# A change to a kernel

A Trainium2 kernel in raw Bass. Each change is traced through the code before it is run; then its result is given, and at the end why.

## The inputs

From the reference program:

~~~python
D_MODEL = 1024
BATCH = 1
SEQ = 512
DEPTH = 1
HEAD_DIM = 64
ROPE_THETA = 10000.0
RMS_EPS = 1e-6
NEG_INF = -1e30
Q_BLOCK = 64
A_HEADS = 8
IDX_HEADS = 8
IDX_DIM = 32
DSA_TOPK_MAX = 256
B_HEADS = 8
B_KV_HEADS = 2
B_GROUP = B_HEADS // B_KV_HEADS
CMP_LEN = 32
CMP_STRIDE = 16
CMP_HIDDEN = 128
SLC_LEN = 64
SLC_TOPN = 16
WINDOW = 512
N_GROUPS = 4
EXPERTS_PER_GROUP = 8
N_EXPERTS = N_GROUPS * EXPERTS_PER_GROUP
TOP_K_INNER = 2
D_EXPERT = 256
MOE_BLOCK = 256
IN_SPLITS = (A_HEADS * HEAD_DIM, HEAD_DIM, HEAD_DIM, IDX_HEADS * IDX_DIM, IDX_DIM, IDX_HEADS,
             B_HEADS * HEAD_DIM, 6 * B_KV_HEADS * HEAD_DIM, 3 * B_HEADS, D_MODEL, D_MODEL)
IN_WIDTH = sum(IN_SPLITS)
SPLIT_POINTS = tuple(int(v) for v in np.cumsum(IN_SPLITS)[:-1])
N_HEADS = 8
QK_NOPE_DIM = 128
QK_ROPE_DIM = 64
V_HEAD_DIM = 128
Q_LORA_RANK = 3 * D_MODEL // 8
KV_LORA_RANK = D_MODEL // 4
Q_BLOCK_2 = 128
CONV_CHANNELS = D_MODEL
CONV_WIDTH = 31
D_FF = 4 * D_MODEL
N_BRANCHES = 2
def setup_inputs(seed=0):
    out = dict(first_inputs(seed))
    for name, value in second_inputs(seed + 1).items():
        if name != "x":
            out[name + "_2"] = value
    for name, value in third_inputs(seed + 2).items():
        if name != "x":
            out[name + "_3"] = value
    return out
def setup_inputs(seed=0):
    import zlib
    import numpy as np
    out = dict(_drawn_inputs(seed))
    spreads = {}
    factors = {'b_group': 8.0, 'fox_bf_3': 4.84}
    for name, (base, spread) in spreads.items():
        noise = np.random.default_rng([zlib.crc32(name.encode()), seed]).standard_normal(out[name].shape)
        drawn = base * np.exp(spread * noise) if base else spread * noise
        out[name] = jnp.asarray(drawn.astype(out[name].dtype))
    for name, factor in factors.items():
        out[name] = (out[name] * factor).astype(out[name].dtype)
    return out
~~~

## The kernel

This version passes the check below. Parts that the changes do not touch are left out, as marked.

~~~python
from collections import deque
from contextlib import ExitStack
import numpy as np
import concourse.bass as bass
from concourse import mybir
ALU = mybir.AluOpType
ACT = mybir.ActivationFunctionType
F32 = mybir.dt.float32
F32R = mybir.dt.float32r
U32 = mybir.dt.uint32
I32 = mybir.dt.int32
AX = mybir.AxisListType.X
P = 128
L = 512
D = 1024
# ... lines 16 to 89 left out
        self.go, self.own, self.ends, self.name = engine, own, ends, name
        self.passed, self.last, self.tile = {}, None, 0
    def wait_ge(self, sem, val):
        if val and self.passed.get(sem, 0) < val:
            self.passed[sem] = val
            self.go.wait_ge(sem, val)
    def inc(self, signal, key=None, by=1):
        signal.n += by
        if key is not None:
            assert signal.at.get(key, signal.n) == signal.n, key
            signal.at[key] = signal.n
        self.last = (signal.sem, signal.n)
        return signal.sem, by
# ... lines 103 to 108 left out
        self.slot, self.pieces, self.before, self.freed, self.also = slot, pieces, before, None, []
class Norm:
    def __init__(self, tag, K, n, acc, ring, root, bank):
        self.tag, self.K, self.n, self.acc, self.ring, self.root, self.bank = tag, K, n, acc, ring, root, bank
    def square(self, k):
        return self.acc if k == 0 else self.ring[(k - 1) % len(self.ring)]
def build(nc, a, out):
    with ExitStack() as ctx:
# ... lines 117 to 119 left out
        def signal(name):
            s = Signal(ctx.enter_context(nc.semaphore(name)))
            signals.append(s)
# ... lines 123 to 127 left out
        def at(name, off, shape, dt=F32):
            return nc.alloc_sbuf_tensor_at(name, shape, dt, offset=RBASE + off)
        NSLOT = 4
        slots = [at(f"w{i}", 16 * KB * i, [P, 4096]) for i in range(NSLOT)]
        slots += [at(f"w{4 + i}", o, [P, 2048]) for i, o in enumerate((0, 8 * KB, 80 * KB, 80 * KB + 38400))]
        slots += [at(f"w{8 + i}", o, [P, n]) for i, (o, n) in enumerate(
# ... lines 134 to 136 left out
        pair = [(at(f"ws{i}h", o * KB, [P, 1024], F32R), at(f"ws{i}l", (o + 4) * KB, [P, 1024], F32R))
                for i, o in enumerate((48, 56, 160))]
        ps = [ctx.enter_context(nc.psum_tensor(f"ps{i}", [P, 512], F32)) for i in range(8)]
        tm = [sb(f"t{i}", [P, 512]) for i in range(8)]
# ... lines 141 to 162 left out
        mm, tp = signal("s_mm"), signal("s_tp")
        ev, hi, own_a = signal("s_ev"), signal("s_hi"), signal("s_act")
        dv, lo, own_v = signal("s_dv"), signal("s_lo"), signal("s_dve")
        pl = signal("s_pl")
# ... lines 167 to 174 left out
        in_cw, in_g3, out_x = signal("s_cw"), signal("s_g3"), signal("s_out")
# ... lines 176 to 180 left out
        ident, ones = C("ident"), C("ones")
        sw64, sw32 = C("swap64"), C("swap32")
        def vcol(name, k):
            return vec[:, VCOL[name] + k:VCOL[name] + k + 1]
# ... lines 185 to 188 left out
        def slab(slot, pieces):
            slabs.append(Slab(slot, pieces, in_slot.get(slot)))
            in_slot[slot] = len(slabs) - 1
            return len(slabs) - 1
        def columns(slot, w, cols, K=8):
            n = sum(m for _, m in cols)
            pieces, off = [], 0
            for c0, m in cols:
                pieces.append((slots[slot][:, 0:K * n].rearrange("p (k n) -> p k n", k=K)[:, :, off:off + m],
# ... lines 198 to 200 left out
            return s, slots[slot][:, 0:K * n].rearrange("p (k n) -> p k n", k=K)
# ... lines 202 to 204 left out
        def tile(s, v, K, ring=(0, 1, 2)):
            b = ring[next_pair[0] % len(ring)]
            next_pair[0] += 1
            tiles.append((s, v, K, b, in_pair.get(b)))
            in_pair[b] = len(tiles) - 1
        def stream(slot, w, cols, K=8, ring=(0, 1, 2)):
            s, v = columns(slot, w, cols, K)
            first = len(tiles)
            for c in range(0, sum(m for _, m in cols), P):
                tile(s, v[:, :, c:min(c + P, v.shape[2])], K, ring)
            slabs[s].freed = (lo, ("lo", len(tiles) - 1))
            return list(range(first, len(tiles)))
        def pair_of(t):
            K, n = tiles[t][2], tiles[t][1].shape[2]
            return [b[:, 0:K * n].rearrange("p (k n) -> p k n", k=K) for b in pair[tiles[t][3]]]
        def act_hi(e, upto):
            while e.tile <= min(upto, e.tile_end):
# ... lines 222 to 227 left out
        def dve_lo(e, upto):
            while e.tile <= min(upto, e.tile_end):
# ... lines 230 to 239 left out
        def pe_tile(e, t, bank, src, arrived=None):
            e.wait_ge(*lo(("lo", t)))
            p, K = pair_of(t), tiles[t][2]
            for k in range(K):
# ... lines 244 to 248 left out
                i = e.go.matmul(bank, p[1][:, k, :], high, start=False, stop=k == K - 1)
            i.then_inc(*e.inc(mm, ("tile", t)))
        def products(e, bank, pairs, key):
            n = len(pairs)
            for j, (lt, rt) in enumerate(pairs):
                i = e.go.matmul(bank, lt, rt, start=j == 0, stop=j == n - 1)
            i.then_inc(*e.inc(mm, key))
        def idle_products(e, bank, n):
            o = CCOL["cm"][0]
            for _ in range(n):
                e.go.matmul(bank[:], ident, con[:, o:o + 512], start=True, stop=True)
        def products_at(e, items, key):
            for dst, lt, rt in items:
                i = e.go.matmul(dst, lt, rt, start=True, stop=True)
            i.then_inc(*e.inc(mm, key))
        def pair_at(name, off):
            return (at(name + "_hi", off * KB, [P, 8, 512], F32R), at(name + "_lo", (off + 16) * KB, [P, 8, 512], F32R))
        def turns(e, items, key):
            for dst, src in items:
                k = src.shape[0]
                i = e.go.transpose(dst, src, ident[0:k, 0:k])
# ... lines 270 to 274 left out
        def dve_fold(e, N, k):
            e.wait_ge(*ev((N.tag, "sq", k)))
            if k > 1:
                e.wait_ge(*dv((N.tag, "add", k - 1)))
            e.go.tensor_tensor(N.acc[:], N.acc[:], N.square(k)[:], ALU.add).then_inc(*e.inc(dv, (N.tag, "add", k)))
        def pe_sum(e, N):
            e.wait_ge(*dv((N.tag, "add", N.K - 1)))
            products_at(e, [(N.bank[:, i:i + 1], N.acc[:, P * i:P * i + P], ones[:, 0:1]) for i in range(NT)], (N.tag, "sum"))
        def pe_sum_most(e, N):
            e.wait_ge(*dv((N.tag, "add", N.K - 2)))
            for i in range(NT):
                e.go.matmul(N.bank[:, i:i + 1], N.acc[:, P * i:P * i + P], ones[:, 0:1], start=i == 0, stop=False, skip_group_check=True)
        def pe_sum_last(e, N):
            e.wait_ge(*ev((N.tag, "sq", N.K - 1)))
            s = N.square(N.K - 1)
            for i in range(NT):
                m = e.go.matmul(N.bank[:, i:i + 1], s[:, P * i:P * i + P], ones[:, 0:1], start=False, stop=True, skip_group_check=True)
            m.then_inc(*e.inc(mm, (N.tag, "sum")))
        def act_root(e, N):
            e.wait_ge(*mm((N.tag, "sum")))
            e.wait_ge(*dv("eps"))
            e.go.activation(N.root, N.bank[:, 0:NT], ACT.Sqrt, bias=eps, scale=1.0 / N.n).then_inc(*e.inc(ev, (N.tag, "root")))
# ... lines 297 to 309 stand in the diff
                m = e.go.matmul(N.bank[:, P * i:P * i + P], s, s, start=k == 0 and i == 0, stop=k == N.K - 1 and i == NT - 1)
            m.then_inc(*e.inc(mm, (N.tag, "gram", k)))
        def dve_diagonal(e, N):
            def four(v):
                return v.rearrange("p (i n) -> p i n", i=NT)
            e.wait_ge(*mm((N.tag, "gram", N.K - 1)))
            every = bass.AP(tensor=ident.tensor, offset=ident.offset, ap=[ident.ap[0], [0, NT], *ident.ap[1:]])
            e.go.tensor_tensor(four(N.acc[:]), four(N.bank[:]), every, ALU.mult).then_inc(*e.inc(own_v))
            e.wait_ge(*e.last)
            e.go.tensor_reduce(N.root, four(N.acc[:]), AX, ALU.add).then_inc(*e.inc(dv, (N.tag, "sum")))
        def act_root_of(e, N):
            e.wait_ge(*dv((N.tag, "sum")))
            e.go.activation(N.root, N.root, ACT.Sqrt, bias=eps, scale=1.0 / N.n).then_inc(*e.inc(ev, (N.tag, "root")))
        def dve_row(e, N):
            e.wait_ge(*mm((N.tag, "row")))
# ... lines 325 to 416 left out
        nth = {g: r for r, g in enumerate(turned_)}
# ... lines 418 to 425 left out
        def p1_ahead(g):
            if g < G_VSL:
                return min(g + 1, split_t[6])
            return max([t for g_, t in split_t.items() if g_ <= g], default=-1) + 2
# ... lines 430 to 441 left out
        def p1_sp(e):
# ... lines 443 to 450 left out
            e.go.dma_start(posi1, bass.AP(tensor=src.tensor, offset=src.offset, ap=[[0, P], [1, 512]])
                           ).then_inc(*e.inc(in_pos, 1, 16))
        def p1_act(e):
# ... lines 454 to 463 left out
            for g in range(NG):
# ... lines 465 to 476 left out
                elif kind in ("rope", "both"):
                    f = -0.125 if g < 4 or kind == "both" else 1.0
                    r = nth[g]
                    e.go.activation(dst, b[:], ACT.Copy, scale=f).then_inc(*e.inc(own_a))
                    e.wait_ge(*dv(("sw", r - 3) if r >= 3 else ("h1", 7)))
                    for q in range(4):
                        to, of = 32 * q, 32 * (q ^ 1)
                        e.go.activation(ps[5 + r % 3][to:to + 32, :], b[of:of + 32, :], ACT.Copy, scale=f if q % 2 else -f
# ... lines 485 to 493 left out
                if g == G_VC:
                    for which, (raw, gr) in enumerate(((kcr, G_KC), (vcr, G_VC))):
# ... lines 496 to 506 left out
        def p1_dve(e):
# ... lines 508 to 512 left out
            for k in range(1, 8):
                dve_fold(e, n1, k)
# ... lines 515 to 517 left out
            for k in range(8):
                e.go.scalar_tensor_tensor(out=h[:, k, :], in0=x[:, k, :], scalar=vcol("norm_mix", k), in1=n1.bank[:],
# ... lines 520 to 831 left out
        def att1_act(e):
            e.tile_end = gate_t[15]
            e.wait_ge(*dv(("roped", len(turned_) - 1)))
            for t in range(LAST):
                if t < NU:
# ... lines 837 to 841 left out
                    if kind == "c":
                        e.go.activation(sv_of(t), sv_of(t), ACT.Exp, scale=-1.0).then_inc(*e.inc(ev, ("exp", t)))
# ... lines 844 to 861 left out
        def att1_pool(e):
            for t in range(NU):
# ... lines 864 to 869 left out
                e.go.tensor_scalar(p, p, R[:, hh:hh + 1], gate_col(t), ALU.mult, ALU.mult).then_inc(*e.inc(pl, ("scaled", t)))
# ... lines 871 to 973 left out
        def merge_pe(e, M, src, then=None, banks=None, begun=0):
# ... lines 975 to 1038 left out
        def split_act(e, pairs_, src, tag, arrived=None):
# ... lines 1040 to 1105 left out
        def grown(e, k):
            e.go.activation(h[:, k, :], x[:, k, :], ACT.Copy, scale=vcol("norm_ffn", k)).then_inc(*e.inc(ev, ("h2", k)))
        def mixE_dve(e):
# ... lines 1109 to 1119 left out
            for m in range(8):
# ... lines 1121 to 1123 left out
                e.go.tensor_scalar(lw[:, m, :], lw[:, m, :], vcol("norm_ffn", m), None, ALU.mult).then_inc(*e.inc(dv, ("lw", m)))
# ... lines 1125 to 1194 left out
        def route_sp(e):
# ... lines 1196 to 1200 left out
            e.go.dma_start(lb[:, 0:4], bass.AP(tensor=bg.tensor, offset=bg.offset, ap=[[0, P], [1, 4]])).then_inc(*e.inc(in_l, None, 16))
            e.go.dma_start(lb[:, 4:36], bass.AP(tensor=be.tensor, offset=be.offset, ap=[[0, P], [1, 32]])).then_inc(*e.inc(in_l, "l", 16))
# ... lines 1203 to 1207 left out
        def tokens_sp(e):
            e.wait_ge(*dv(("yE", 15)))
            src = a["tokens"]
            e.go.dma_start(tokens, bass.AP(tensor=src.tensor, offset=src.offset, ap=[[0, P], [1, 512]])).then_inc(*e.inc(in_tok, "tok", 16))
        def route_pe(e):
            def row(j):
# ... lines 1214 to 1216 left out
                if j >= 4:
                    e.wait_ge(*ev(("row", *rows_[j - 4])))
# ... lines 1219 to 1238 left out
            def spread_columns(bank, v, key):
                items = []
# ... lines 1241 to 1247 left out
            e.wait_ge(*ev(("row", NT - 1, 1)))
# ... lines 1249 to 1258 left out
        def route_act(e):
# ... lines 1260 to 1263 left out
            e.go.activation(r2, ps[7][:, 0:4], ACT.Sqrt, bias=eps, scale=1.0 / D).then_inc(*e.inc(ev, ("n2", "root")))
            grown(e, 7)
            e.wait_ge(*dv(("n2", "recip")))
            for i in range(NT):
                for c in range(2):
                    e.wait_ge(*tp(("row", i, c)))
                    e.go.activation(rowb[i][:, 512 * c:512 * c + 512], ps[row_nth[i, c] % 4][:], ACT.Copy, scale=r2[:, i:i + 1]
                                    ).then_inc(*e.inc(ev, ("row", i, c)))
                e.wait_ge(*e.last)
                e.go.dma_start(d_h[P * i:P * i + P, :], rowb[i]).then_inc(*e.inc(out_row[i], "row", 16))
# ... lines 1274 to 1487 left out
        def moe_act(e, b0, b1):
            def turned_x(bb):
                for c in range(2):
                    e.wait_ge(*tp(("x", bb, c)))
                    for i in range(2, NT):
                        e.wait_ge(*out_row[i]("row"))
# ... lines 1494 to 1567 left out
        def pos2_sp(e):
            e.wait_ge(*dv(("n2", "recip")))
# ... lines 1570 to 1600 left out
        def back_act(e):
# ... lines 1602 to 1608 left out
            for k in range(8):
                e.wait_ge(*dv(("xm", NMAIN - 1, k)))
                e.go.activation(hpV[0][:, k, :], x[:, k, :], ACT.Copy, scale=gain34[:, k:k + 1]).then_inc(*e.inc(ev, ("hpV", k)))
# ... lines 1612 to 1620 left out
            e.go.activation(roots[1], n4.bank[:, 0:NT], ACT.Copy, scale=1.0 / D).then_inc(*e.inc(ev, "mean4"))
# ... lines 1622 to 1624 left out
        def back_dve(e):
# ... lines 1626 to 1658 left out
            e.go.tensor_tensor(roots[1], r2, roots[0], ALU.mult).then_inc(*e.inc(dv, ("n4", "recip")))
# ... lines 1660 to 1680 left out
        def head_weights(j):
            v = slots[8 + j][:, 0:2304].rearrange("p (k n) -> p k n", k=3)
            pieces = []
            for k in range(3):
                src = a["w_uq_2"][P * k:P * k + P, 768 * j:768 * j + 768].rearrange("p (h d) -> p h d", h=4)
                pieces.append((v[:, k, 0:512].rearrange("p (h d) -> p h d", h=4), src[:, :, 0:128]))
                pieces.append((v[:, k, 512:768].rearrange("p (h d) -> p h d", h=4), src[:, :, 128:192]))
            uq.append((slab(8 + j, pieces), v))
# ... lines 1689 to 1691 left out
        s_kv = slab(2, [(kv_v[:, j], a[w_].rearrange("(k p) c d -> p k (c d)", p=P)) for j, w_ in enumerate(("w_uk_2", "w_uv_2"))])
# ... lines 1693 to 1695 left out
        for t in fill_t[6:]:
            low_on_pool.add(t)
            slabs[tiles[t][0]].freed = (pl, ("lo", t))
        K1 = len(slabs)
        for s in range(K0, K1):
            if slabs[s].before is None:
                slabs[s].also.append(MOE_END)
# ... lines 1703 to 1714 left out
        def p2_pe(e):
# ... lines 1716 to 1730 left out
            def rows34(k):
                if k == 1:
                    pe_spread(e, n4)
                    pe_spread(e, n3)
# ... lines 1735 to 1751 left out
            pe_spread(e, n_q)
            e.wait_ge(*dv(("p2", 1)))
            pe_tile(e, fill_t[1], ps[1][:], hpV)
            pe_spread(e, n_kv)
            e.wait_ge(*dv(("p2", 5)))
            products(e, ps[4][:], [(sw64, tm[7][:])], "swkr")
            for j in range(2, P2_FILL):
                e.wait_ge(*dv(("p2", j)))
                pe_tile(e, fill_t[j], ps[j][:], hpN, (lambda k: pl(("hpN", k))) if j == 2 else None)
        def hpn_u(k):
            return tm[1 + k % 2]
        def p2_act(e):
# ... lines 1764 to 1770 left out
            e.wait_ge(*mm(("n4", "row")))
            e.go.activation(r34[:], n4.bank[:], ACT.Copy).then_inc(*e.inc(ev, "r34"))
            act_hi(e, qk_t[5])
            e.wait_ge(*mm(("n3", "row")))
# ... lines 1775 to 1788 left out
        def fill_act(e, j):
            if j % 2 == 0:
                e.wait_ge(*mm(("tile", fill_t[j])))
                e.wait_ge(*dv(("fill", j - 1)))
                if j == 0:
                    e.wait_ge(*dv(("scaled", 0)))
                e.go.activation(sig_of(j)[:], fill_bank(j)[:], ACT.Tanh, scale=0.5).then_inc(*e.inc(ev, ("fill", j)))
            act_hi(e, fill_t[j] + 2)
        def fill_dve(e, j):
            m = j // 2
            if j < 2:
                e.wait_ge(*mm(("tile", fill_t[j])))
                e.go.tensor_tensor(fill_bank(j)[:], fill_bank(j)[:], r34[:], ALU.mult).then_inc(*e.inc(dv, ("scaled", j)))
            if j != P2_FILL - 1:
                dve_lo(e, fill_t[j] + 2)
            if j % 2:
# ... lines 1805 to 1810 left out
                if j == 1:
                    e.wait_ge(*dv(("scaled", 1)))
# ... lines 1813 to 1822 left out
        def conv_dve(e, n):
            for _ in range(n):
# ... lines 1825 to 1829 left out
                if k == first:
# ... lines 1831 to 1837 left out
                    i = e.go.tensor_scalar(b, u, cw[:, m, k:k + 1], vcol("conv_b_2", m), ALU.mult, ALU.add)
                elif k == first + 1:
                    i = e.go.tensor_scalar(b, u, cw[:, m, k:k + 1], None, ALU.mult)
                elif k < 31:
                    e.wait_ge(*dv(("cv", m, k - 2)))
                    if k == 30:
                        e.wait_ge(*pl(("cvs", m - 1)))
# ... lines 1845 to 1853 left out
        def shared_act(e, m, k):
            e.wait_ge(*dv(("fill", 2 * m + 1)))
            e.wait_ge(*dv("cw"))
            if k:
                last = (m, k - 2) if k > 2 else (m - 1, SHARED - k)
                e.wait_ge(*pl(("cx", *last)))
            e.go.activation(tap_room(k) if k else cv[:, m, :], ureg[:, m % 2, k:k + 512], ACT.Copy, scale=cw[:, m, k:k + 1]
                            ).then_inc(*e.inc(ev, ("cx", m, k)))
        def shared_pool(e, m, k):
            if k:
                e.wait_ge(*ev(("cx", m, k)))
                e.wait_ge(*pl(("cx", m, k - 1)))
                e.go.tensor_tensor(cv[:, m, :], cv[:, m, :], tap_room(k), ALU.add).then_inc(*e.inc(pl, ("cx", m, k)))
        def shared_sum_pool(e, m):
# ... lines 1868 to 1875 stand in the diff
            for k in range(8):
                e.wait_ge(*ev(("hpN", k)))
                e.go.tensor_tensor(hpN[1][:, k, :], hpn_u(k)[:], hpN[0][:, k, :].bitcast(F32), ALU.subtract).then_inc(*e.inc(pl, ("hpN", k)))
        def p2_dve(e):
            def take(g):
                e.wait_ge(*mm(("tile", qk_t[g])))
                e.go.tensor_tensor(qk_dst[g], ps[g][:], r34[:], ALU.mult).then_inc(*e.inc(dv, ("p2", g)))
            def norm(k0, k1):
                for k in range(k0, k1):
                    e.wait_ge(*pl(("hpN", k - 2)))
# ... lines 1886 to 1893 left out
            dve_fold(e, n_q, 1)
            dve_fold(e, n_q, 2)
# ... lines 1896 to 1899 left out
            dve_fold(e, n_kv, 1)
# ... lines 1901 to 1908 left out
            scaled(e, n_q, cq, cq, "q_norm_2", "cq")
            dve_row(e, n_kv)
            scaled(e, n_kv, ckv, ckv, "kv_norm_2", "ckv")
# ... lines 1912 to 1931 left out
        def dealt(t):
            for j, end in enumerate(fill_end):
# ... lines 1934 to 1937 left out
        def fills_at(t):
            return [P2_FILL + j for j, end in enumerate(fill_end) if end == t + 1]
# ... lines 1940 to 1945 left out
        for t in range(STEPS2):
            shared_at[t] = [left.pop(0) for _ in range(2) if left and left[0][0] < inputs]
            for _ in range(taps_at(t)):
                if conv < len(taps2) and taps2[conv][0] < inputs:
                    if taps2[conv][1] == 31 and taps2[conv][0] < 7:
                        done_at.setdefault(t, []).append(taps2[conv][0])
# ... lines 1952 to 1954 left out
        def fill_pe(e, upto):
            while e.fill < upto:
                j, r = P2_FILL + e.fill // 24, e.fill % 24
                if r == 0:
                    e.wait_ge(*(pl if fill_t[j] in low_on_pool else lo)(("lo", fill_t[j])))
# ... lines 1960 to 1995 left out
        def head2_act(e, hh, part):
# ... lines 1997 to 2002 left out
            if part == "qr":
                e.wait_ge(*mm(("s2", 4 * (hh - 3) + 3)))
                e.go.activation(roped_pair(hh), bank[:], ACT.Copy, scale=-SC2).then_inc(*e.inc(own_a))
                e.wait_ge(*(dv(("qr", hh - 2)) if hh else dv("kr")))
                for q in range(4):
                    to, of = 32 * q, 32 * (q ^ 1)
                    e.go.activation(tm[7][to:to + 32, :], bank[of:of + 32, :], ACT.Copy, scale=-SC2 if q % 2 else SC2
                                    ).then_inc(*e.inc(ev if q == 3 else own_a, ("qr", hh) if q == 3 else None))
            elif part == "qn":
                e.wait_ge(*mm(("s2", last)))
                e.go.activation(qn, bank[:], ACT.Copy, scale=-SC2).then_inc(*e.inc(ev, ("qn", hh)))
# ... lines 2014 to 2026 left out
        def att2_pe(e):
# ... lines 2028 to 2040 left out
            for t in range(STEPS2):
# ... lines 2042 to 2059 left out
                if 0 <= t - 2 < NU2:
# ... lines 2061 to 2064 left out
                    e.wait_ge(*pl(("dg2", t - 2)))
                    for j in range(i + 1):
                        r = e.go.transpose(b[:, P * j:P * j + P], s[:, P * j:P * j + P], ident)
# ... lines 2068 to 2079 left out
        def att2_act(e):
            for part in ("qr", "qn", "kn", "vv"):
                head2_act(e, 0, part)
            for t in range(STEPS2):
                ahead = units2[t][0] + 1 if t < NU2 and units2[t][0] < 7 else None
                if t < NU2:
# ... lines 2086 to 2089 left out
                    e.go.activation(s[:, 0:n], ps[t % 2][:, 0:n], ACT.Exp, bias=m[:, 0:1], scale=-1.0, accum_out=m[:, 2:3]
# ... lines 2091 to 2096 left out
                if 0 <= t - 3 < NU2 and units2[t - 3][1] == 0:
                    hh = units2[t - 3][0]
                    e.wait_ge(*mm(("o2", t - 3)))
                    if hh >= 6:
                        e.wait_ge(*pl(("cx", 6, SHARED - 2 + hh % 2)))
# ... lines 2102 to 2115 left out
        def att2_pool(e):
            for t in range(STEPS2):
                if 0 <= t - 1 < NU2:
                    s = tm[(t - 1) % 4][:, 0:P * (units2[t - 1][1] + 1)]
                    e.wait_ge(*dv(("rc2", t - 1)))
                    e.go.tensor_scalar(s, s, sm[(t - 1) % 12][:, 3:4], ones[:, 0:1], ALU.mult, ALU.mult).then_inc(*e.inc(pl, ("dg2", t - 1)))
                for j in fills_at(t):
                    if j + 2 < 16:
# ... lines 2124 to 2126 left out
                        e.go.tensor_tensor(p[1], tiles[u][1], p[0].bitcast(F32), ALU.subtract).then_inc(*e.inc(pl, ("lo", u)))
# ... lines 2128 to 2158 left out
        def ln_pe(e, m):
            if m == 3:
                e.wait_ge(*dv(("qr", 7)))
                e.wait_ge(*pl(("cvadd", 7)))
# ... lines 2163 to 2168 left out
        def conv_sum_pool(e):
            e.wait_ge(*dv(("qr", 6)))
            for k in range(1, 8):
                e.wait_ge(*(dv(("cv", 7, 31)) if k == 7 else pl(("cvs", k))))
                e.wait_ge(*pl(("cvadd", k - 1)))
                e.go.tensor_tensor(tm[7][:], cv[:, 0, :] if k == 1 else tm[7][:], cv[:, k, :], ALU.add
                                   ).then_inc(*e.inc(pl, ("cvadd", k)))
        def ln_act(e, m):
# ... lines 2177 to 2182 left out
            if m == 7:
                for k in range(8):
                    e.wait_ge(*dv(("cvn", k)))
                    e.go.activation(cv[:, k, :], cv[:, k, :], ACT.Silu, bias=vcol("conv_ln_b_2", k)).then_inc(*e.inc(ev, ("cvs", k)))
        def last_taps(e, n):
            conv_dve(e, 8 if n < 8 else len(taps2))
        def ln_dve(e, m):
            if m == 4:
# ... lines 2191 to 2194 left out
                for k in range(8):
                    e.go.tensor_tensor(cv[:, k, :], cv[:, k, :], tm[3][:], ALU.subtract).then_inc(*e.inc(dv, ("cv0", k)))
                    if k >= 2:
                        dve_fold(e, n_ln, k - 1)
                dve_fold(e, n_ln, 7)
            if m == 5:
                dve_recip(e, n_ln)
            if m == 6:
                dve_row(e, n_ln)
                scaled(e, n_ln, cv, cv, "conv_ln_g_2", "cvn")
# ... lines 2205 to 2212 left out
        mN.append(Merge("mNb", w2, 3776, a["w_pw2_2"], cv, hiN, at("cv_lo", 80 * KB, [P, 8, 512], F32R), lambda k: ev(("cvs", k)),
                        [(mm, ("tile", mN[0].wy[7]))], merged2, True, rot, "b_pw2_2", lead=1))
        oN = [t for c in range(2) for t in stream(next(rot), a["w_out_2"], [(512 * c, 512)])]
        slabs[N_FIRST].also.append((mm, ("qn", 7)))
        slabs[N_FIRST + 1].also += [(mm, ("s2", NU2 - 1)), (mm, ("qn", 7)), (pl, ("lo", fill_t[15]))]
# ... lines 2218 to 2220 left out
        def mixN_act(e):
# ... lines 2222 to 2232 left out
            for m in range(8):
                e.wait_ge(*pl(("x6", m)))
                e.go.activation(hpN[0][:, m, :], x[:, m, :], ACT.Copy, scale=vcol("norm_mlp_pre_2", m)).then_inc(*e.inc(ev, ("hpF", m)))
            act_root_of(e, n7)
        def add_norm(e, N, src, gain, tag, then):
            dve_recip(e, N)
            dve_row(e, N)
            for k in range(8):
                e.go.scalar_tensor_tensor(out=src[:, k, :], in0=src[:, k, :], scalar=vcol(gain, k), in1=N.bank[:], op0=ALU.mult,
# ... lines 2242 to 2246 left out
        def add_pool(e, src, tag):
            for k in range(8):
                e.wait_ge(*dv((tag, "part", k)))
                e.go.tensor_tensor(x[:, k, :], x[:, k, :], src[:, k, :], ALU.add).then_inc(*e.inc(pl, (tag, k)))
        def norm_split_dve(e, N, gain, hp, tag, bufs, then=None):
# ... lines 2252 to 2255 left out
            for k in range(8):
                e.wait_ge(*dv((tag, k - len(bufs))))
                e.go.scalar_tensor_tensor(out=bufs[k % len(bufs)][:], in0=x[:, k, :], scalar=vcol(gain, k), in1=N.bank[:], op0=ALU.mult,
# ... lines 2259 to 2270 left out
        def mixN_dve(e):
# ... lines 2272 to 2275 left out
            for m in range(8):
                dve_lo(e, oN[m] + 2)
                if 1 <= m < 7:
                    dve_fold(e, n6, m)
            def low(k):
                e.wait_ge(*ev(("hpF", k)))
                e.go.scalar_tensor_tensor(out=hpN[1][:, k, :], in0=x[:, k, :], scalar=vcol("norm_mlp_pre_2", k),
# ... lines 2283 to 2286 left out
        def mixN_pe(e):
# ... lines 2288 to 2293 left out
            idle_products(e, ps[6], 2)
# ... lines 2295 to 2302 left out
            idle_products(e, ps[5], 1)
            pe_spread(e, n6)
            idle_products(e, ps[5], 2)
# ... lines 2306 to 2309 left out
        for c in range(9):
            if c < 8:
                f1[c] = stream(next(rot), a["w_ff1_2"], [(512 * c, 512)])
            if c:
                f2[c - 1] = stream(next(rot), a["w_ff2_2"][512 * c - 512:512 * c, :], [(0, 1024)], K=4)
        F_END = len(tiles)
        n8 = Norm("n8", 8, D, tm[3], tm[4:6], roots[1], ps[7])
        n9 = Norm("n9", 8, D, tm[0], tm[1:3], roots[0], ps[2])
        r9 = tm[2]
        def ffn_pe(e):
            def first_k(k):
                e.wait_ge(*pl(("x6", k)))
# ... lines 2322 to 2325 left out
            for c in range(9):
                if c < 8:
                    for m in range(4):
# ... lines 2329 to 2332 left out
                        if j == 1:
                            pe_spread(e, n7)
# ... lines 2335 to 2342 left out
            idle_products(e, ps[6], 1)
            pe_sum_most(e, n8)
            pe_sum_last(e, n8)
            idle_products(e, ps[6], 1)
            pe_spread(e, n8)
            idle_products(e, ps[6], 2)
        def ffn_act(e):
# ... lines 2350 to 2356 left out
            for c in range(9):
                if c < 8:
                    for m in range(4):
                        j = 4 * c + m
                        act_hi(e, f1[c][m] + 2)
                        if j == 0:
                            e.wait_ge(*mm(("n7", "row")))
# ... lines 2364 to 2369 left out
                if c:
                    for m in range(8):
                        act_hi(e, f2[c - 1][m] + 2)
                        if c == 8:
                            e.wait_ge(*dv(("yF", 56 + m)))
                            act_square(e, n8, m, yF[:, m, :])
            act_root(e, n8)
            e.tile_end = tG + 1
            act_hi(e, tG + 1)
            for k in range(8):
                e.wait_ge(*pl(("x8", k)))
                e.go.activation(hpU[0][:, k, :], x[:, k, :], ACT.Copy, scale=vcol("norm_g_3", k)).then_inc(*e.inc(ev, ("hpU", k)))
            act_root_of(e, n9)
        def ffn_dve(e):
# ... lines 2384 to 2389 left out
            for c in range(9):
# ... lines 2391 to 2402 left out
                if c:
                    for m in range(8):
                        j = 8 * (c - 1) + m
                        dve_lo(e, f2[c - 1][m] + 2)
                        e.wait_ge(*mm(("tile", f2[c - 1][m])))
                        b = ps[3 + j % 3][:]
                        if c == 1:
                            i = e.go.tensor_copy(yF[:, m, :], b)
                        else:
# ... lines 2412 to 2419 stand in the diff
                                          in1=hpU[0][:, k, :].bitcast(F32), op0=ALU.mult, op1=ALU.subtract).then_inc(*e.inc(dv, ("hpU", k)))
            add_norm(e, n8, yF, "norm_mlp_post_2", "x8", lowU)
            e.tile_end = len(tiles) - 1
            dve_lo(e, tG + 1)
            dve_diagonal(e, n9)
            dve_lo(e, tG + 2)
            dve_recip(e, n9)
        w3 = a["w_in_3"]
        hp3 = pair_at("hpc", 64)
# ... lines 2429 to 2446 left out
        for hh in range(4):
            ml_t.append(stream(next(rot), w3, [(256 * hh, 256), (1024 + 256 * hh, 256)])
# ... lines 2449 to 2454 left out
        for hh in range(8):
            fox_t.append(stream(next(rot), w3, [(5128 + 1024 * q + P * hh, P) for q in range(4)]))
        SP_ = len(slabs)
        m3.append(Merge("m3b", w3, 12304, a["w_branch_3"][1], y3, hi3, lo3, lambda k: dv(("F", "y", 4 * k + 3)),
                        [(mm, ("F", "o", 31)), (dv, ("F", "y", 31))], merged3, True, rot, lead=1))
        for g in range(4):
            pool_t.append(stream(next(rot), w3, [(9232 + 256 * g, 256), (10256 + 256 * g, 256)]))
        m3.append(Merge("m3c", w3, 13328, a["w_branch_3"][2], y3, hi3, lo3, lambda k: dv(("yP", k)),
                        [(mm, ("pw", 7)), (dv, ("yP", 7))], merged3, True, rot, lead=1))
        o3_t = [t for c in range(2) for t in stream(next(rot), a["w_out_3"], [(512 * c, 512)])]
        n10 = Norm("n10", 8, D, tm[3], tm[4:6], roots[1], ps[7])
# ... lines 2466 to 2470 left out
        def gates_pe(e):
# ... lines 2472 to 2482 left out
            for k in range(8):
                e.wait_ge(*pl(("x8", k)))
# ... lines 2485 to 2488 left out
        def gates_pe2(e):
            e.wait_ge(*ev("floor"))
            e.wait_ge(*dv("Am"))
            turns(e, [(ps[0][:, 8 * i + 4 * w_:8 * i + 4 * w_ + 4], src[0:4, P * i:P * i + P])
                      for i in range(NT) for w_, src in enumerate((Am, ig))], "cols")
        def gates_act(e):
            e_ = tm[1]
            def tap0(q):
                e.wait_ge(*dv(("M", "ev", q, 0)))
                e.go.activation(hb3[1][:, q, :], raws[q % 2][:, 0:512], ACT.Copy, scale=conv3[:, channel(0, q), 0:1]
# ... lines 2499 to 2504 left out
            e.wait_ge(*mm(("n9", "row")))
# ... lines 2506 to 2510 left out
            e.go.activation(e_[0:12, :], e_[0:12, :], ACT.Exp, scale=-1.0).then_inc(*e.inc(own_a))
# ... lines 2512 to 2521 left out
            e.go.activation(ig[0:4, :], ig[0:4, :], ACT.Exp, scale=-1.0).then_inc(*e.inc(ev, "floor"))
# ... lines 2523 to 2548 left out
        def gates_pool(e):
            for k in range(8):
                e.wait_ge(*ev(("hp3", k)))
                e.go.tensor_tensor(hp3[1][:, k, :], tm[4 + k % 3][:], hp3[0][:, k, :].bitcast(F32), ALU.subtract
                                   ).then_inc(*e.inc(pl, ("hp3", k)))
        def gates_dve(e):
# ... lines 2555 to 2558 left out
            def norm(k0, k1):
                for k in range(k0, k1):
                    e.wait_ge(*pl(("hp3", k - 3)))
                    g.scalar_tensor_tensor(out=tm[4 + k % 3][:], in0=x[:, k, :], scalar=vcol("norm_g_3", k), in1=r9[:], op0=ALU.mult,
# ... lines 2563 to 2599 left out
        def constant(name, n):
            c = C(name)[0:n, 0:1]
            return bass.AP(tensor=c.tensor, offset=c.offset, ap=[c.ap[0], [0, 512]])
# ... lines 2603 to 2605 left out
        def spread(rows, n, r):
            idc = ident[0:n, r:r + 1]
            return [(bass.AP(tensor=idc.tensor, offset=idc.offset, ap=[idc.ap[0], [0, P]]), rows[0:n, :])]
# ... lines 2609 to 2617 left out
        plan_m, NM = plan3(4, (0, 1, 2, 3, 4, 5, "row", "v0", "v1"), ((0, 1), (2, 3), (4, "row"), (5, "v0")), ("v1",))
        unit3 = [(hh, i) for hh in range(8) for i in (3, 2, 1, 0)]
        EARLY = tuple(("M", "ev", q, 0) for q in range(6))
        class Stage3:
            def __init__(self, tag, plan, n, units, lag):
                self.tag, self.units, self.lag = tag, units, lag
                keys, self.nth, self.evicted = [], {}, []
                for t in range(-1, n):
                    if 0 <= t - 2 < units:
                        keys.append((tag, "t", t - 2))
                    if lag is not None and 0 <= t - lag < units:
                        keys.append((tag, "ot", t - lag))
                    for q, hh in plan[t]:
                        if q in ("v0", "v1", "v"):
                            keys.append((tag, q, hh))
# ... lines 2633 to 2739 left out
        def ml_act(e):
            def exp(t):
                if 0 <= t < 16:
# ... lines 2743 to 2745 left out
                    e.go.activation(w[:, 0:n], w[:, 0:n], ACT.Exp, bias=cols3[:, i, hh:hh + 1], scale=-1.0).then_inc(*e.inc(ev, ("M", "e", t)))
# ... lines 2747 to 2750 left out
            for t in range(-1, NM):
# ... lines 2752 to 2764 left out
                for q, hh in plan_m[t]:
# ... lines 2766 to 2769 left out
                    if q == "row":
                        e.wait_ge(*mm(("M", "row", hh)))
# ... lines 2772 to 2778 left out
                    if q < 4:
# ... lines 2780 to 2784 left out
                        e.go.activation(o, r[:, 0:512], ACT.Copy, scale=conv3[:, ch, 0:1]).then_inc(*e.inc(ev, ("M", "tap0", q, hh)))
# ... lines 2786 to 2793 left out
        def ml_dve(e):
            def wt(t):
                if 0 <= t < 16:
                    hh, i = unit3[t]
                    n = P * (i + 1)
                    if i == 3:
                        e.wait_ge(*ev(("M", "ev", "row", hh)))
# ... lines 2801 to 2858 left out
        def gz_act(e):
            for j, t in enumerate(gz_t):
# ... lines 2861 to 2864 left out
                if j == 3:
                    e.go.activation(pick[:], ident[:, 4:12], ACT.Copy).then_inc(*e.inc(own_a))
# ... lines 2867 to 2891 left out
        plan_f, NF = plan3(8, (0, 1, 2, "row", 3, "v"), ((0,), (1,), (2, "row"), (3, "v")), ())
        SF = Stage3("F", plan_f, NF, 32, None)
        turnsF = Turns(SF.keys, lambda k: False)
        def fox_pe(e):
# ... lines 2896 to 2898 left out
            for t in range(-1, NF):
# ... lines 2900 to 2905 left out
                if 0 <= t - 2 < 32:
                    i, key, w = unit3[t - 2][1], ("F", "t", t - 2), tm[(t - 2) % 4]
                    b = turnsF.bank(key)
                    e.wait_ge(*pl(("F", "p", t - 2)))
# ... lines 2910 to 2918 left out
                for q, hh in plan_f[t]:
# ... lines 2920 to 2926 left out
                    if q == "row":
                        e.wait_ge(*dv("Bc"))
                        idc = pick[:, hh:hh + 1]
                        every = bass.AP(tensor=idc.tensor, offset=idc.offset, ap=[idc.ap[0], [0, P]])
                        products(e, SF.bank(q, hh)[:], [(every, Bc_hi[:]), (every, Bc_lo[:])], ("F", "row", hh))
# ... lines 2932 to 2946 left out
        def fox_act(e):
            for t in range(-1, NF):
                if 0 <= t < 32:
# ... lines 2950 to 2952 left out
                    e.go.activation(w[:, 0:n], w[:, 0:n], ACT.Exp, bias=m[:, 0:1], scale=-1.0, accum_out=m[:, 2:3]).then_inc(*e.inc(ev, ("F", "e", t)))
                if 0 <= t - 2 < 32:
                    fox_take(e, ("F", "t", t - 2), False)
                for q, hh in plan_f[t]:
# ... lines 2957 to 2960 left out
                    if q == "row":
                        e.wait_ge(*mm(("F", "row", hh)))
# ... lines 2963 to 2968 left out
                    if q == 0:
                        i_ = e.go.activation(buf[:, 0, :], b[:], ACT.Copy, scale=-128 ** -0.5)
# ... lines 2971 to 2979 left out
        def fox_pool(e):
            for t in range(32):
                w, m = tm[t % 4][:, 0:P * (unit3[t][1] + 1)], sm[t % 12]
                e.wait_ge(*dv(("F", "rc", t)))
                e.go.tensor_scalar(w, w, m[:, 3:4], ones[:, 0:1], ALU.mult, ALU.mult).then_inc(*e.inc(pl, ("F", "p", t)))
        def fox_dve(e):
            def wt(t):
                if 0 <= t < 32:
                    hh, i = unit3[t]
                    n = P * (i + 1)
                    if i == 3:
                        e.wait_ge(*ev(("F", "ev", "row", hh)))
                    e.wait_ge(*tp(("F", "t", t - 4)))
                    e.go.tensor_tensor(tm[t % 4][:, 0:n], fb[hh % 2][:, 3, 0:n], cm(i), ALU.add).then_inc(*e.inc(dv, ("F", "wt", t)))
            for t in range(-1, NF):
                if 0 <= t < 32:
# ... lines 2996 to 2999 left out
                    e.go.tensor_tensor_reduce(out=w[:, 0:n], in0=ps[t % 2][:, 0:n], in1=w[:, 0:n], scale=1.0, scalar=3e38, op0=ALU.add,
# ... lines 3001 to 3013 left out
                for q, hh in plan_f[t]:
                    if q == "v":
                        fox_take(e, ("F", "v", hh), True)
                    elif q != "row":
# ... lines 3018 to 3024 left out
        def pool_sp(e):
            e.wait_ge(*mm(("F", "row", 7)))
# ... lines 3027 to 3058 left out
        def pool_dve(e):
            def out_(g):
                for m in range(2):
# ... lines 3062 to 3064 left out
                    e.go.scalar_tensor_tensor(out=y3[:, k, :], in0=ps[3 + k % 3][:], scalar=vcol("pool_scale_3", k), in1=tm[k % 4][:],
# ... lines 3066 to 3093 left out
            out_(3)
        def mix3_pe(e, n, banks):
            for w_ in banks:
                e.wait_ge(*w_)
            merge_pe(e, m3[n], hp3)
        def out3_act(e):
            e.wait_ge(*mm(("tile", m3[2].tiles[7])))
            split_act(e, hp3, merged3, "hpO", lambda k: dv(("m3c", "used", k)))
            for m in range(8):
                act_hi(e, o3_t[m] + 2)
# ... lines 3104 to 3120 stand in the diff
                    e.wait_ge(*ev(("m3c", "sig", 5 + m)))
# ... lines 3122 to 3136 stand in the diff
                s = slabs[e.tile]
                if s.before is not None:
                    e.wait_ge(*slabs[s.before].freed[0](slabs[s.before].freed[1]))
                for other, key in s.also:
                    e.wait_ge(*other(key))
                for j, (dst, src) in enumerate(s.pieces):
                    e.go.dma_start(dst, src).then_inc(*e.inc(land[s.slot], e.tile if j == len(s.pieces) - 1 else None, 16))
                e.tile += 1
        def sp_program(e):
# ... lines 3146 to 3229 left out
        def pool_program(e):
            att1_pool(e)
            for r in out_row:
                e.wait_ge(*r("row"))
            moe_pool(e, 1, NMAIN)
            if_more(e, extra_blocks(e), lambda e: moe_pool(e, NMAIN, NB), [])
            p2_pool(e)
            att2_pool(e)
            conv_sum_pool(e)
            add_pool(e, mo, "x6")
# ... lines 3240 to 3245 stand in the diff
            f(Lane(Still(), own, ends, name))
        counted = True
        total = {s.sem: s.n for s in signals}
        for s in signals:
            s.n = 0
        with nc.Block() as block:
            @block.sync
            def _(e):
                sp_program(Lane(e, own_s, ends, "sp"))
# ... lines 3255 to 3269 left out
def kernel(**inputs):
# ... lines 3271 to 3274 left out
    x = {k: _np.asarray(v) for k, v in inputs.items()}
# ... lines 3276 to 3296 left out
    for n, v in given.items():
# ... lines 3298 to 3303 left out
~~~

## The check

Each version is built for the chip and then run in the instruction-level simulator with its race detector on. The run must end, and the outputs must be finite and agree with the reference within bounds. A version can fail by a data race, a semaphore race, a deadlock, NaN or inf, wrong values, a read of memory that it has not written, or a refusal by the build. The simulator fills memory that was never written with NaN and refuses most reads of bytes that still belong to an earlier tile.

## Change 1, to the kernel above

~~~diff
--- before.py
+++ after.py
@@ -297,13 +297,15 @@
         def dve_recip(e, N):
             e.wait_ge(*ev((N.tag, "root")))
             e.go.reciprocal(N.root, N.root).then_inc(*e.inc(dv, (N.tag, "recip")))
-        def pe_spread(e, N):
-            e.wait_ge(*dv((N.tag, "recip")))
+        def spread_of(N, bank):
             items = []
             for i in range(NT):
                 c = N.root[:, i:i + 1]
-                items.append((N.bank[:, P * i:P * i + P], bass.AP(tensor=c.tensor, offset=c.offset, ap=[c.ap[0], [0, P]]), ident))
-            products_at(e, items, (N.tag, "row"))
+                items.append((bank[:, P * i:P * i + P], bass.AP(tensor=c.tensor, offset=c.offset, ap=[c.ap[0], [0, P]]), ident))
+            return items
+        def pe_spread(e, N):
+            e.wait_ge(*dv((N.tag, "recip")))
+            products_at(e, spread_of(N, N.bank), (N.tag, "row"))
         def pe_gram(e, N, k, src):
             for i in range(NT):
                 s = src[:, P * i:P * i + P]
@@ -1868,8 +1870,8 @@
             e.wait_ge(*dv(("cv", m, 31)))
             e.wait_ge(*pl(("cx", m, SHARED - 1)))
             e.go.tensor_tensor(cv[:, m, :], cv[:, m, :], cv[:, 7, :], ALU.add).then_inc(*e.inc(pl, ("cvs", m)))
-        def scaled(e, N, dst, src, gain, tag):
-            for k in range(N.K):
+        def scaled(e, N, dst, src, gain, tag, upto=None):
+            for k in range(upto or N.K):
                 e.go.scalar_tensor_tensor(out=dst[:, k, :], in0=src[:, k, :], scalar=vcol(gain, k), in1=N.bank[:], op0=ALU.mult,
                                           op1=ALU.mult).then_inc(*e.inc(dv, (tag, k)))
         def p2_pool(e):
@@ -2412,8 +2414,8 @@
                             e.wait_ge(*dv(("yF", j - 8)))
                             i = e.go.tensor_tensor(yF[:, m, :], yF[:, m, :], b, ALU.add)
                         i.then_inc(*e.inc(dv, ("yF", j)))
-                        if c == 8 and m >= 2:
-                            dve_fold(e, n8, m - 1)
+                        if c == 8 and 1 <= m < 7:
+                            dve_fold(e, n8, m)
             def lowU(k):
                 e.wait_ge(*ev(("hpU", k)))
                 e.go.scalar_tensor_tensor(out=hpU[1][:, k, :], in0=x[:, k, :], scalar=vcol("norm_g_3", k),
@@ -3104,17 +3106,26 @@
                 e.wait_ge(*dv(("xO", m)))
                 act_square(e, n10, m, x[:, m, :])
             act_root(e, n10)
+            for m in (7,):
+                e.go.activation(x[:, m, :], x[:, m, :], ACT.Copy, scale=vcol("final_g_3", m)).then_inc(*e.inc(ev, ("grown3", m)))
+            e.wait_ge(*mm("row3"))
+            e.go.activation(tm[6][:], ps[6][:], ACT.Copy).then_inc(*e.inc(ev, "row3"))
+        def out3_pool(e):
+            e.wait_ge(*ev("row3"))
+            for m in (7,):
+                e.wait_ge(*ev(("grown3", m)))
+                e.go.tensor_tensor(x[:, m, :], x[:, m, :], tm[6][:], ALU.mult).then_inc(*e.inc(pl, ("fin3", m)))
         def out3_dve(e):
             split_dve(e, hp3, merged3, "hpO")
             for m in range(8):
                 dve_lo(e, o3_t[m] + 2)
                 e.wait_ge(*mm(("tile", o3_t[m])))
                 e.go.tensor_tensor(x[:, m, :], x[:, m, :], ps[m % 3][:], ALU.add).then_inc(*e.inc(dv, ("xO", m)))
-                if m >= 2:
-                    dve_fold(e, n10, m - 1)
+                if 1 <= m < 7:
+                    dve_fold(e, n10, m)
             dve_recip(e, n10)
             dve_row(e, n10)
-            scaled(e, n10, x, x, "final_g_3", "fin3")
+            scaled(e, n10, x, x, "final_g_3", "fin3", 7)
         def out3_pe(e):
             for m in range(8):
                 if m < 3:
@@ -3122,15 +3133,14 @@
                 else:
                     e.wait_ge(*dv(("xO", m - 3)))
                 pe_tile(e, o3_t[m], ps[m % 3][:], hp3, (lambda k: dv(("hpO", k))) if m == 0 else None)
-            idle_products(e, ps[6], 1)
             pe_sum_most(e, n10)
             pe_sum_last(e, n10)
-            idle_products(e, ps[6], 1)
             pe_spread(e, n10)
+            products_at(e, spread_of(n10, ps[6]), "row3")
         def out_sp(e):
-            for k in range(8):
-                e.wait_ge(*dv(("fin3", k)))
-                e.go.dma_start(out[P * k:P * k + P, :], x[:, k, :]).then_inc(*e.inc(out_x, "x" if k == 7 else None, 16))
+            for n, k in enumerate((0, 1, 2, 3, 4, 5, 7, 6)):
+                e.wait_ge(*(pl if k == 7 else dv)(("fin3", k)))
+                e.go.dma_start(out[P * k:P * k + P, :], x[:, k, :]).then_inc(*e.inc(out_x, "x" if n == 7 else None, 16))
             e.wait_ge(*out_x("x"))
         def load_slabs(e, upto):
             while e.tile < upto:
@@ -3240,6 +3250,7 @@
             add_pool(e, yF, "x8")
             gates_pool(e)
             fox_pool(e)
+            out3_pool(e)
         ends, counted = {}, False
         for f, own, name in ((sp_program, own_s, "sp"), (pe_program, own_t, "pe"), (act_program, own_a, "act"),
                              (dve_program, own_v, "dve"), (pool_program, own_p, "pool")):
~~~

### Trace

1. Hunks in order.
 - `pe_spread` is split: `spread_of(N, bank)` builds four items from `N.root` and `ident`, and `pe_spread` waits and calls `products_at`.
 - `scaled` gains `upto`.
 - `ffn_dve` folds n8 as `1 <= m < 7`, `dve_fold(e, n8, m)`.
 - `out3_act` adds an in-place gain on x[:, 7, :], a wait on mm "row3", and a copy of ps[6] to tm[6].
 - New `out3_pool` multiplies x[:, 7, :] by tm[6] and increments pl ("fin3", 7).
 - `out3_dve` folds n10 earlier and scales only k = 0..6.
 - `out3_pe` drops two idle products on ps[6] and adds four products into ps[6], key "row3".
 - `out_sp` stores in the order 0..5, 7, 6.
 - `pool_program` calls `out3_pool` last.

2. `spread_of`. With NT = 4 and P = 128 the items write columns 0-127, 128-255, 256-383 and 384-511 of `bank`. For `pe_spread` the bank is `N.bank`, with the same stationary view, moving operand, wait and key. The refactor is the identity for every earlier norm.

3. `scaled`. The default `upto=None` gives `range(N.K)`, so n_q, n_kv and n_ln keep their counts. The n10 call gives k = 0..6, incrementing dv ("fin3", 0..6).

4. Fold set for n8. Formerly m = 2..7 folded m-1, that is 1..6. Now m = 1..6 folds 1..6. The same six keys ("n8", "add", 1..6) come out, and `pe_sum_most` still waits on add K-2 = 6. Square 7 still goes to `pe_sum_last`.

5. Could the earlier fold deadlock? At m the DVE waits ev ("n8", "sq", m). Act produces it after `act_hi(e, f2[c - 1][m] + 2)` and `e.wait_ge(*dv(("yF", 56 + m)))`. The DVE issues yF 56+m just before the fold, so that wait is met.
 - For m = 1, `act_hi` reaches tile f2[1]+2 = f2[3]. With a ring of three pairs its buffer was last used by f2[0], and the DVE already waited for tile f2[1].
 - For m = 6 the reach is one past f2[7]. The first tile bound for ffn_act is on left-out lines. The printed `while e.tile <= min(upto, e.tile_end)` caps the reach, and `e.tile_end = tG + 1` is set only after `act_root`. Nothing printed ties that reach to yF 63.
 - The PE needs lo f2[7], which the DVE emitted at m = 5, so the PE is not held by fold 6 either.
 `mixN_dve` has the identical shape for n6. No cycle shows.

6. Square buffers. `square(k)` is ring[(k-1) % 2]; for n10 k = 7 gives tm[4], and k = 5 also gave tm[4]. Square 7 must follow add 5, and add 5 now comes sooner. Whatever wait `act_square` holds is met earlier, never later. For n10 folds 1..6 the same argument runs: the DVE emits xO m, then fold m waits sq m, and Act waits xO m before squaring. `act_hi(e, o3_t[m] + 2)` needs the pair used by o3_t[m]-1, which the PE finished before tile m in program order. Closed.

7. In-place gain: `activation(x[:, 7, :], x[:, 7, :], ACT.Copy, scale=vcol("final_g_3", 7))`. Does Act see the final x7? It waited dv ("xO", 7) in the square loop. Is the square's read of x7 done? `act_root` waits mm ("n10", "sum"), and `pe_sum_last` waited ev ("n10", "sq", 7), so it is complete. Does the DVE still touch x7? `scaled` now stops at 6. Of Act and the DVE, one writer remains.

8. The bank ps[6]. `products_at(e, spread_of(n10, ps[6]), "row3")` sits after `pe_spread`, which waited dv ("n10", "recip") on the same lane, so `N.root` holds the reciprocal. `reciprocal` runs in place on roots[1], and nobody writes it afterwards in the printed lines.
 - Could an older reader of ps[6] still be active? The removed idle product wrote ps[6] before the sums without a wait of its own. The new write comes later and behind recip, which is behind all earlier DVE work and, through sq 7 and root, behind earlier Act work. The ordering is stronger.
 - Each product has `start=True` in one bank. The Trainium skill's PSUM page says `first_mm` clears written bits over the bank, not data, and these column ranges are disjoint with nothing accumulated afterwards. All four values stay.

9. Bank conflicts. The DVE reads ps[7] in `scaled` while the PE writes ps[6]: different banks. Act reads ps[6] only after mm "row3", which is attached to the last product; the Trainium skill states that matmuls complete in program order. No further PE write follows. No same-bank overlap.

10. tm[6]. Who else used it? `gates_pool` reads tm[4 + k % 3] at k = 2 and 5; hp3 was consumed long before. n10 uses tm[3], tm[4], tm[5]. Uses by DVE and PE precede recip or row3 in their own streams, and Act waits row3. Left-out lines of the merge may use tm[6] too, but the DVE, PE and Act ones fall under the same chain. The byte range is [P, 512] fp32, matching ps[6].

11. `out3_pool`. It waits ev "row3", then ev ("grown3", 7). Act increments grown3 before row3, so the second wait is elided by `passed`; the higher count covers it since both come from Act in order. Both inputs and the output are SBUF, as the GpSimd rule on PSUM requires. x7 and tm[6] are written before the read. The previous Pool access to x is `add_pool` for x8, whose results the whole third part waited on.

12. Keys. `inc` asserts that a key has one count. mm "row3", ev "row3", ev ("grown3", 7) and pl ("fin3", 7) appear nowhere else in the printed lines; norm rows use tuples such as ("n10", "row"). A clash with an unseen line cannot be judged.

13. `out_sp`. For n = 0..5 it waits dv fin3 0..5; n = 6 is k = 7 and waits pl; n = 7 is k = 6, dv fin3 6, tagged "x". Eight increments of 16 precede "x", so the final wait covers all stores. Row block P*k matches x[:, k, :]. Does waiting on pl before k = 6 block anyone? Neither Pool nor DVE waits on these stores.

14. Value: x7 becomes x7·gain, then times the row broadcast, the same product as the others up to rounding. An omitted or doubled gain would be an error, but the DVE no longer scales k = 7.

15. Weighing. No fault was found. The riskiest new access is the Pool's in-place multiply of x[:, 7, :], closed by `e.wait_ge(*ev("row3"))` together with `scaled(..., 7)`. What remains is a key clash or a tm[6] user in left-out lines. The forecast is a pass.

Verdict before the run: it passes the check (chance of passing: 90 in 100).

### Result

The version passed the check.

## Why change 1 passed

A near version failed with a data race:

~~~text
PsumBankConflict: PSUM bank conflict (core 0): Activation READ(ps7) and the earlier DVE READ(ps7) both use PSUM bank 7, partitions 0-31, and nothing orders them: the earlier instruction is DVE instruction #2596 and engine Activation is only synchronized with DVE instructions through #2590.
[cut]
~~~

From that version to this one (the hunks that bear on the fault; one other is left out):

~~~diff
--- before.py
+++ after.py
@@ -298,11 +298,13 @@
             e.wait_ge(*ev((N.tag, "root")))
             e.go.reciprocal(N.root, N.root).then_inc(*e.inc(dv, (N.tag, "recip")))
-        def pe_spread(e, N):
-            e.wait_ge(*dv((N.tag, "recip")))
+        def spread_of(N, bank):
             items = []
             for i in range(NT):
                 c = N.root[:, i:i + 1]
-                items.append((N.bank[:, P * i:P * i + P], bass.AP(tensor=c.tensor, offset=c.offset, ap=[c.ap[0], [0, P]]), ident))
-            products_at(e, items, (N.tag, "row"))
+                items.append((bank[:, P * i:P * i + P], bass.AP(tensor=c.tensor, offset=c.offset, ap=[c.ap[0], [0, P]]), ident))
+            return items
+        def pe_spread(e, N):
+            e.wait_ge(*dv((N.tag, "recip")))
+            products_at(e, spread_of(N, N.bank), (N.tag, "row"))
         def pe_gram(e, N, k, src):
             for i in range(NT):
@@ -3105,11 +3107,11 @@
                 act_square(e, n10, m, x[:, m, :])
             act_root(e, n10)
-            for m in (6, 7):
+            for m in (7,):
                 e.go.activation(x[:, m, :], x[:, m, :], ACT.Copy, scale=vcol("final_g_3", m)).then_inc(*e.inc(ev, ("grown3", m)))
-            e.wait_ge(*mm((n10.tag, "row")))
-            e.go.activation(tm[6][:], n10.bank[:], ACT.Copy).then_inc(*e.inc(ev, "row3"))
+            e.wait_ge(*mm("row3"))
+            e.go.activation(tm[6][:], ps[6][:], ACT.Copy).then_inc(*e.inc(ev, "row3"))
         def out3_pool(e):
             e.wait_ge(*ev("row3"))
-            for m in (6, 7):
+            for m in (7,):
                 e.wait_ge(*ev(("grown3", m)))
                 e.go.tensor_tensor(x[:, m, :], x[:, m, :], tm[6][:], ALU.mult).then_inc(*e.inc(pl, ("fin3", m)))
@@ -3135,7 +3137,8 @@
             pe_sum_last(e, n10)
             pe_spread(e, n10)
+            products_at(e, spread_of(n10, ps[6]), "row3")
         def out_sp(e):
-            for n, k in enumerate((0, 1, 2, 6, 3, 4, 7, 5)):
-                e.wait_ge(*(pl if k > 5 else dv)(("fin3", k)))
+            for n, k in enumerate((0, 1, 2, 3, 4, 5, 7, 6)):
+                e.wait_ge(*(pl if k == 7 else dv)(("fin3", k)))
                 e.go.dma_start(out[P * k:P * k + P, :], x[:, k, :]).then_inc(*e.inc(out_x, "x" if n == 7 else None, 16))
             e.wait_ge(*out_x("x"))
~~~

The place most likely to break is the new Act read of a PSUM bank while the DVE still runs `scaled` for n10. `scaled` reads `in1=N.bank[:]`, and `n10` is built on `ps[7]`. In this version Act reads a different bank: `e.go.activation(tm[6][:], ps[6][:], ACT.Copy)`, filled by `products_at(e, spread_of(n10, ps[6]), "row3")`, and `e.wait_ge(*mm("row3"))` holds the read until those products are complete.

The near version had `e.go.activation(tm[6][:], n10.bank[:], ACT.Copy)` after a wait on the n10 row only. That wait orders Act behind the PE, not behind the DVE, which passes the same row wait in `dve_row` and then reads ps7 too. The message names exactly this: Activation READ(ps7) against DVE READ(ps7), nothing ordering them.

The deciding rule is in the message and in the Trainium skill's PSUM page: two engines on one bank and quadrant collide, reads against reads included. Two smaller risks close in code: `scaled(..., 7)` leaves x[:, 7, :] to Act and Pool, and `out_sp` waits `pl` for k == 7.

On a chip. No chip run of this version is shown, and a pass in the simulator leaves that open.

The trace in hindsight. The forecast was right. Step 9 decided it: the DVE reads ps[7] in `scaled`, the PE writes and Act reads ps[6], and Act waits on "row3". Step 9 applied the bank rule to both readers, which is what the near version broke.

Step 5 left Act's reach past f2[7] in `act_hi` open on unprinted bounds, and steps 10 and 12 rested on left-out users of tm[6] and left-out keys. The pass settles these for the simulated run: no deadlock, race or key assertion occurred. Step 8's account of older ps[6] users also leaned partly on unseen lines.

To carry over. When a second engine is given a read of a PSUM bank that another engine is still reading, check for an order between the two readers or a separate bank; a common wait on the producing matmul orders neither reader against the other.
